# A change to a kernel

A Trainium2 kernel in raw Bass. Each change is traced through the code before it is run; then its result is given, and at the end why.

## The inputs

From the reference program:

~~~python
D_MODEL = 1024
BATCH = 1
SEQ = 128
DEPTH = 1
DEC_BATCH = 1
DEC_SEQ = 512
PAST_LEN = 128
GRID_W = 64
H_ATT = 8
HEAD_DIM = 64
D_ATT = H_ATT * HEAD_DIM
D_HYENA = 512
D_MIX = D_ATT + D_HYENA
D_IN = 3 * D_ATT + 3 * D_HYENA
NA_ROWS = 8
NA_COLS = 16
Q_BLOCK = 128
SHORT_CONV = 3
FILTER_BANDS = 16
EMB_DIM = 1 + 2 * FILTER_BANDS
FILTER_FF = 64
DECAY_TARGET = 1e-2
FAST_DECAY_PCT = 0.3
SLOW_DECAY_PCT = 1.5
MIN_DECAY = math.log(DECAY_TARGET) / SLOW_DECAY_PCT
MAX_DECAY = math.log(DECAY_TARGET) / FAST_DECAY_PCT
N_GROUPS = 4
EXPERTS_PER_GROUP = 4
N_EXPERTS = N_GROUPS * EXPERTS_PER_GROUP
TOP_K = 2
D_EXPERT = 512
N_MOD = 6
EPS = 1e-6
NEG_INF = -1e30
kernel_name = "hybrid_na_hyena_hmoe_diffusion_step"
f32 = jnp.float32
~~~

The reference program's inputs, by name, type and shape:

~~~text
x_prompt: float32 [1, 128, 1024]
x_sample: float32 [1, 512, 1024]
cache_k: float32 [1, 1, 128, 8, 64]
cache_v: float32 [1, 1, 128, 8, 64]
c: float32 [1, 1024]
c_ctx: float32 [1024]
w_ada: float32 [1, 1024, 6144]
b_ada: float32 [1, 6144]
norm1_g: float32 [1, 1024]
w_in: float32 [1, 1024, 3072]
rpb: float32 [1, 8, 15, 31]
conv_w: float32 [1, 3, 1536]
conv_b: float32 [1, 1536]
filt_w1: float32 [1, 33, 64]
filt_b1: float32 [1, 64]
filt_w2: float32 [1, 64, 64]
filt_b2: float32 [1, 64]
filt_w3: float32 [1, 64, 1024]
filt_freq: float32 [1, 64]
hyena_skip: float32 [1, 512]
gnorm_att: float32 [1, 512]
gnorm_hyena: float32 [1, 512]
w_out: float32 [1, 1024, 1024]
norm2_g: float32 [1, 1024]
router_grp_w: float32 [1, 1024, 4]
router_grp_b: float32 [1, 4]
router_exp_w: float32 [1, 1024, 16]
router_exp_b: float32 [1, 16]
w_gate: float32 [1, 16, 1024, 512]
w_up: float32 [1, 16, 1024, 512]
w_down: float32 [1, 16, 512, 1024]
final_g: float32 [1024]
~~~

## The kernel

This version passes the check below. Parts that the changes do not touch are left out, as marked.

~~~python
import math
from contextlib import ExitStack
import numpy as np
import concourse.bass as bass
from concourse import mybir
F32 = mybir.dt.float32
F16 = mybir.dt.float16
F32R = mybir.dt.float32r
I32 = mybir.dt.int32
U32 = mybir.dt.uint32
ALU = mybir.AluOpType
ACT = mybir.ActivationFunctionType
AX = mybir.AxisListType.X
P = 128
D = 1024
KT = D // P
LAT, CTX = 512, 128
TOK = LAT + CTX
NT = TOK // P
CT = NT - 1
H, DH = 8, 64
CH = 512
CB = CH // P
GRID_W, NA_ROWS, NA_COLS = 64, 8, 16
ROWS = LAT // GRID_W
FF, EMB = 64, 33
# ... lines 27 to 36 left out
QW = 1024
# ... lines 38 to 47 left out
PAIRS = H // 2
def heads(v):
    return 2 * v, 2 * v + 1
STEPS = PAIRS * NT + 9
FILL = {2: [("wh", 0, 0)], 3: [("wh", 1, 0)], 4: [("wh", 2, 0)], 5: [("wh", 3, 0)], 6: [("wh", 0, 1)],
        7: [("wa", 0, 0)], 8: [("wa", 0, 1)], 9: [("wh", 1, 1)], 10: [("wh", 2, 1)], 11: [("wa", 1, 0)],
        12: [("wa", 1, 1), ("h2", 0)], 13: [("wh", 3, 1)], 14: [("wh", 4, 0)], 15: [("wa", 2, 0)],
        16: [("wa", 2, 1), ("h2", 1)], 17: [("wh", 4, 1)], 19: [("wa", 3, 0)], 20: [("wa", 3, 1)],
        21: [("wa", 4, 0)], 22: [("wa", 4, 1)]}
ROUTE_BEHIND_VALUES = {PAIRS * NT: 2}
ROUTER_STEP = 9
LOGITS_AT = {13: 0, 17: 1, 21: 2}
ROUTE_LAST_STEP = PAIRS * NT + 2
SUMS = [f for v in range(STEPS) for f in FILL.get(v, ()) if f[0] != "h2"]
LATE_STEP = PAIRS * NT + 1
ADDED = {f: i + 1 for i, f in enumerate(SUMS)}
def fillers_out(v):
    if v == LATE_STEP:
        return []
    return (FILL[v - 1] if v == LATE_STEP + 1 else []) + FILL.get(v, [])
def stat_of(v):
    return v // PAIRS - 1 if v > PAIRS and v % PAIRS == 2 and v // PAIRS <= NT else None
PHASES = (2, 0, 3, 1)
def psum_jobs():
    jobs = []
    turn = [0, 0]
    def add(name, eng, bank=None):
        if bank is None:
# ... lines 76 to 130 left out
            for cb in range(CB):
                add(("inv", cb), "dve")
            add(("invp",), "dve")
        else:
            add(("hst",), "dve")
    for t in range(NT):
        add(("V", t), "act")
    add(("ada", 2), "dve", 7)
    add(("nk",), "act")
    for v in range(-1, STEPS):
        if v + 1 < PAIRS * NT:
            for u in heads(v + 1):
                add(("s", u), "dve", u % 2)
        if stat_of(v) is not None:
            add(("ast", stat_of(v)), "dve", 7)
        if v == ROUTER_STEP:
            add(("rsh",), "dve", 7)
        for f in FILL.get(v, ()):
            if f[0] == "h2":
                add_route(f[1])
            else:
                add(f, "dve", 5 + turn[1] % 2)
                turn[1] += 1
        if 1 <= v <= PAIRS * NT and v % PAIRS == 0:
            add(("o", v // PAIRS - 1), "dve", 4)
        if v in ROUTE_BEHIND_VALUES:
            add_route(ROUTE_BEHIND_VALUES[v])
        if v in LOGITS_AT:
            add(("rt", LOGITS_AT[v]), "dve", 7)
        if v == ROUTE_LAST_STEP:
            add(("xrT", NT - 1, 0), "act", 0)
            add(("xrT", NT - 2, 0), "act", 2)
            add(("xrT", NT - 2, 1), "dve", 3)
            add(("xrT", NT - 1, 1), "act", 4)
            add(("rp", NT - 2), "act", 7)
            add(("rp", NT - 1), "act", 1)
            add(("rt", NT - 2), "dve", 7)
            add(("rt", NT - 1), "dve", 1)
        if 0 <= v < PAIRS * NT:
            for u in heads(v):
                add(("pt", u), "act", 2 + u % 2)
    add(("rank",), "dve", 7)
    add(("total",), "dve", 6)
    return jobs
JOBS = psum_jobs()
JOB = {name: i for i, (name, _, _) in enumerate(JOBS)}
ORD = {}
LATER = {("ast", NT - 1): ("wa", NT - 1, 0), ("mcol",): ("xT", 0), ("kf", 1, 0, 1): ("hy", 0, 0),
         **{("hy", 0, cb): ("hy", 0, cb + 1) for cb in range(CB - 1)}}
for _name, _bank, _eng in JOBS:
    if _name not in LATER.values():
        while _name is not None:
            ORD[_name] = 1 + sum(1 for n in ORD if JOBS[JOB[n]][2] == _eng)
            _name = LATER.get(_name)
LOADS = [(("ada", 0, 0), 0), (("ada", 0, 1), 1), (("ada", 0, 2), 2), (("ada", 0, 3), 3), (("win", WVH), 0),
         (("win", WX1), 1), (("win", WX0), 2), (("ada", 1, 0), 3), (("ada", 1, 1), 3), (("ada", 1, 2), 0),
         (("win", WQ), 1), (("tables",), 3), (("ada", 1, 3), 2), (("win", WK), 2), (("ada", 2, 0), 1), (("win", WV), 1),
         (("ada", 2, 1), 3), (("ada", 2, 2), 2), (("ada", 2, 3), 3), (("wout", 0), 1), (("wout", 1), 2)]
CHUNKS = [c for c, _ in LOADS]
IN_SLOT = [s for _, s in LOADS]
NRING = 4
# ... lines 192 to 197 stand in the diff
WIN_KB = [[167, 171, 133.5, 125], [182, 186, 190, 194], [167, 171, 140, 178],
          [188, 192, 167, 171], [178, 182, 188, 192], [0, 4, 8, 12]]
HYROW = range(3)
HALF = LAT // 2
FORWARD = 2 * 4 * P
TABLES = FORWARD + 2 * 2 * 2 * HALF
FRONT = 3 * P
def last_jobs():
    out = []
    for c in CHUNKS:
        if c[0] == "ada":
            out.append(("ada", c[1]) if c[2] == ADA_PARTS - 1 else None)
        elif c[0] == "tables":
            out.append(("inv", CB - 1))
        elif c[0] == "wout":
            out.append(("wa", NT - 1, c[1]))
        elif c[1] in HY:
            out.append(("hyp", HY.index(c[1]), 1))
        else:
            out.append({WQ: ("qp", 1), WK: ("kp", 1), WV: ("V", NT - 1)}[c[1]])
    return out
LAST_JOB = last_jobs()
def program(nc, a, outs):
    ctx = ExitStack()
    with ctx:
        def sb(name, shape, dt=F32):
            return ctx.enter_context(nc.sbuf_tensor(name, shape, dt))
        def sem(name):
            return ctx.enter_context(nc.semaphore(name))
        bank = [ctx.enter_context(nc.psum_tensor(f"bank{i}", [P, 512], F32)) for i in range(8)]
        KB = 256
        def part(name, kb, shape, dt=F32R):
            if not kb:
                with nc.sbuf_tensor(name, shape, dt) as t:
                    return t
            with nc.sbuf_tensor(name + "_before", [P, int(kb * KB)], F32), nc.sbuf_tensor(name, shape, dt) as t:
                return t
        xgTh, xgTl = part("xgTh", 92, [P, KT, P]), part("xgTl", 96, [P, KT, P])
        hidTh, hidTl = part("hidTh", 100, [P, FE // P, P]), part("hidTl", 102, [P, FE // P, P])
        last_hidTh, last_hidTl = part("last_hidTh", 108, [P, FE // P, P]), part("last_hidTl", 110, [P, FE // P, P])
        selT = [part(f"selT{s}", 84 + 2.5 * s, [P, TOK]) for s in range(KEPT)]
        yH = [part(f"yH{s}", kb, [P, D]) for s, kb in enumerate((56, 92))]
        yL = [part(f"yL{s}", kb, [P, D]) for s, kb in enumerate((60, 96))]
        hT = part("hT", 84, [P, KT, TOK], F32)
        hTh, hTl = part("hTh", 64, [P, KT, TOK]), part("hTl", 84, [P, KT, TOK])
        WP = [[part(f"WP{c}{r}", kb, [P, QW]) for r, kb in enumerate(kbs)] for c, kbs in enumerate(WIN_KB)]
        WH = part("WH", 128, [P, HALVES, 4, QW])
        slot_kb = [0, 16, 32, 48, 164, 180]
        slot = [part(f"slot{i}", kb, [P, 4 * QW], F32)[:, :] for i, kb in enumerate(slot_kb)]
        WL = [part(f"WL{i}", kb, [P, 4, QW]) for i, kb in enumerate(slot_kb)]
        first_gate = part("first_gate", 106, [P, 4 * QW], F32)[:, :]
        first_gate_low = part("first_gate_low", 106, [P, 4, QW])
        big = sb("big", [P, 198 * KB])
        def at(kb, *shape):
            n = int(np.prod(shape))
            v = big[:, int(kb * KB):int(kb * KB) + n]
            if len(shape) == 1:
                return v
            names = "abcd"[:len(shape)]
            return v.rearrange(f"p ({' '.join(names)}) -> p {' '.join(names)}",
                               **{x: s for x, s in zip(names[1:], shape[1:])})
        x = at(64, NT, D)
# ... lines 260 to 269 left out
        xn = at(178, NT, D)
# ... lines 271 to 295 left out
        gt1 = at(178, 2, D)
        G2 = at(84, 2, D)
        SH2 = [at(92, D), at(96, D)]
        wtmp = at(167, 2, 512)
        h2 = at(56, 2, D)
        xrT, last_xrT = at(12, KT, P), at(0, KT, P)
        sq_out = at(102, 512).bitcast(mybir.dt.bfloat16)
        xg = at(84, 2, D)
        hid = at(104, FE)
        sil = at(106, FE)
        yout = at(108, 2, D)
        gt2 = at(116, 2, D)
        fg = at(124, D)
        yab = at(16, NT, 2, D)
        sqd = at(147, D)
# ... lines 311 to 333 left out
        iota = sb("iota", [P, P + 1], F16)
        tid = sb("tid", [P, NT], F16)
        choice = dftp[:, 1:3, :].rearrange("p a b -> p (a b)")[:, 0:NT * NE * 2].bitcast(F16)\
            .rearrange("p (c t n) -> p c t n", t=NT, n=NE)
        pair = sb("pair", [P, 2, 5, NT], F16)
        zeros = dftp[:, 0, :]
        slot_w = sb("slot_weight", [P, 2])
        last_tok = sb("last_slot_token", [P, KEPT])
        rw = sb("rw", [P, KT, NG + NE])
        rb = sb("rb", [P, NG + NE])
        rwm = at(145, 2, KT, QUAD)
        rparts = at(171, 2, P)
        fold4 = sb("fold_quarters", [P, NG + NE])
        rbm = sb("shifted_router_bias", [P, 2, NG + NE])
        mcol2 = sb("mcol2", [P, 2, KT, 2])
        rshift = sb("router_shift", [2, NG + NE])
        ss = sb("ss", [P, 8, NT])
        rmx = at(144.75, 4)
        nmx = at(144.765625, 4)
        rsum = at(144.78125, 4)
        rinv = at(144.796875, 4)
        lg = at(197, NT, NG + NE)
        SETS = NG + 1
        lsets = at(197, NT * SETS, NG)
        first_of, second_of = at(151, NT, SETS, NG), at(151.5, NT, SETS, NG)
        keys, rest_val = at(152, NT * SETS, NG), at(152.5, NT * SETS, NG)
        either, A2 = at(153, NT, NE), at(153.5, NT, NE)
        max1, max2, low = at(154, NT * SETS, 1), at(154.125, NT * SETS, 1), at(154.25, NT * SETS, 1)
        g_arg, g_exp = at(154.375, NT, NG), at(154.5, NT, NG)
        e_diff, e_prod = at(154.625, NT, SETS), at(154.75, NT, NG)
        e_arg, e_exp, g_sum, e_inv = (at(154.875 + i / 32, NT, 1) for i in range(4))
        most = at(155.125, 1)
        rankm = at(162.5, NT, NE)
        wts = at(163, 2, NT)
        w_first, w_rest = (dftp[:, :, :].rearrange("p a b -> p (a b)")[:, c:c + NT * NE].rearrange("p (t n) -> p t n", n=NE)
                           for c in (P + NT * NE * 2, 3 * P))
        over = sb("over", [1, 1], I32)
        rsh = sb("rsh", [P, 2, NT])
        sel = at(160, 2, NT, P // 2).bitcast(F16)
        idx = at(196, 2, 2).bitcast(I32)
        sidx = at(196.5, 2).bitcast(I32)
        m_dram = nc.dram_tensor("m_scratch", [2, 6 * D], F32).ap()
        h2_dram = nc.dram_tensor("h2_scratch", [TOK, D], F32).ap()
        rs_dram = nc.dram_tensor("r_scratch", [2, NG + NE], F32).ap()
        y_dram = nc.dram_tensor("y_scratch", [2 * TOK, D], F32).ap()
        hTh_ok, hTl_ok = sem("hT_high_ok"), sem("hT_low_ok")
        wp_high, wp_low = sem("w_in_high_ok"), sem("w_in_low_ok")
        pe_full = sem("pe_bank_full")
        drained = {"act": sem("act_bank_drained"), "dve": sem("dve_bank_drained")}
        chunk_in = [sem(f"chunk_in{i}") for i in range(NRING)]
        in_mlp, in_w3, iota_ok, dec_ok, in_cond, in_small, in_x, in_base, in_ctx = (
            sem(n) for n in ("in_mlp", "in_w3", "channel_numbers_ok", "decay_ok", "in_cond", "in_small", "in_x", "in_base", "in_ctx"))
        in_dft, in_fwd, in_cols = sem("in_dft"), sem("in_forward_table"), sem("in_cols")
        x_in = [sem(f"x_tile_in{t}") for t in range(NT)]
        mcol_ok = sem("mcol_ok")
        b_in = [sem(f"b_ada_in{i}") for i in range(ADA_GROUPS)]
        m_out = [sem("m_row_out1"), sem("m_row_out2")]
        ada_used, scond_ok = sem("ada_chunk_used"), sem("scond_cleared")
        w3n_ok = sem("w3_negated")
        gt1_in, g2_in, sh2_in, tail_in = sem("gt1_in"), sem("g2_in"), sem("sh2_in"), sem("tail_in")
        act_chain, dve_chain, pool_chain = sem("act_chain"), sem("dve_chain"), sem("pool_chain")
# ... lines 395 to 401 stand in the diff
        y_ok = sem("y_ok")
        hyo_ok, hsq_ok, hg_ok = sem("hyo_ok"), sem("hsq_ok"), sem("hyena_gained")
# ... lines 404 to 410 stand in the diff
        n_rt, h2_ok = sem("n_rt"), sem("h2_ok")
# ... lines 412 to 417 stand in the diff
        hy_rt, x1_ok = sem("hyena_root"), sem("last_x1_ok")
        assigned, shifted = sem("assigned"), sem("ranks_shifted")
        g2_done = sem("gain2_done")
        gather_go = sem("gather_go")
        sel_ok, idx_full, idx_ok = sem("sel_ok"), sem("idx_full"), sem("idx_ok")
        xg_in = [sem("xg_in0"), sem("xg_in1")]
        high_ok = [sem(f"weight_high_ok_{w}") for w in ("gate", "up", "down")]
        low_ok = [sem(f"weight_low_ok_{w}") for w in ("gate", "up", "down")]
        used = [sem(f"weight_used_{w}") for w in ("gate", "up", "down")]
        xgT_full, xh_ok, xl_ok = sem("xgT_full"), sem("xgT_high_ok"), sem("xgT_low_ok")
        sil_ok, hid_ok = sem("silu_ok"), sem("hid_ok")
        hidT_full, hh_ok, hl_ok = sem("hidT_full"), sem("hidT_high_ok"), sem("hidT_low_ok")
        y_out = [sem("y_out0"), sem("y_out1")]
        yab_in = [[sem(f"results_in{t}{k}") for k in range(2)] for t in range(NT)]
        f_mul, f_sum, both_ok = sem("sum_gated"), sem("sum_full"), sem("results_added")
        sidx_ok, dest_ok = sem("scatter_idx_ok"), sem("dest_ok")
        parts_ok, first_w_full, slot_w_ok = sem("weight_parts_ok"), sem("first_slot_weights_full"), sem("slot_weight_ok")
        table_zero, selT_ok = sem("table_zero"), sem("last_selection_ok")
        zeros_ok = sem("zeros_ok")
        yH_ok, yL_ok = sem("last_high_ok"), sem("last_low_ok")
        x_final = sem("x_final")
        g2row_in, pn_ok = sem("g2row_in"), sem("probs_normed")
        x1_sq = sem("x1_squared")
        osq_ok, osum_ok, hsum_ok = sem("osq_ok"), sem("osum_ok"), sem("hsum_ok")
        stores_ok = sem("stores_ok")
        mcol2_in, rwm_ok, rshift_out, rshift_in = (sem(n) for n in ("mcol2_in", "modulated_router_ok", "router_shift_out",
                                                                   "router_shift_in"))
        x1_half = sem("last_x1_half_squared")
        strip_ok, fold_ok = sem("strip_ok"), sem("fold_ok")
        y_cp = sem("y_copied")
        f_rt, f_ok, f_out = sem("f_rt"), sem("f_ok"), sem("f_out")
        def full(eng, *name):
            eng.wait_ge(pe_full, JOB[name] + 1)
            return bank[JOBS[JOB[name]][1]]
        def have(eng, *name):
            eng.wait_ge(drained[JOBS[JOB[name]][2]], ORD[name])
        def drain(ins, *name):
            return ins.then_inc(drained[JOBS[JOB[name]][2]], 1)
        def wait_past(eng, sema, count):
            if not isinstance(count, int) or count > 0:
                eng.wait_ge(sema, count)
        def win_high(act, c, r):
            i = PROJ[c][1]
            act.wait_ge(chunk_in[IN_SLOT[i]], ARRIVED[i])
            act.copy(WP[c][r][:, :], slot[IN_SLOT[i]][:, r * QW:(r + 1) * QW]).then_inc(wp_high, 1)
        def win_low(dve, c, r):
            i = PROJ[c][1]
            dve.wait_ge(wp_high, 4 * c + r + 1)
            dve.tensor_tensor(WL[IN_SLOT[i]][:, r, :], slot[IN_SLOT[i]][:, r * QW:(r + 1) * QW],
                              WP[c][r][:, :].bitcast(F32), ALU.subtract).then_inc(wp_low, 1)
        def expert_steps(eng, p, step):
            for m in range(3):
                step(p, m // 2, m % 2, m)
            with eng.Fori(1, pairs - 2) as i:
                step(p, i, 1)
                step(p, i + 1, 0)
            for m in range(NE - 3, NE + 1):
                step(p, m // 2, m % 2, m)
        def kept(p, m):
            return isinstance(p, int) and m in (NE - 1, NE)
        def turned_hidden(n):
            return (last_hidTh, last_hidTl) if isinstance(n, int) and n == NE else (hidTh, hidTl)
        def kept_bank(s, h):
            return bank[(5, 0)[s] + h][:, :]
        def quarter(n, s, w, r):
            home = first_gate if isinstance(n, int) and n + w == 0 else slot[ESLOT[3 * s + w]]
# ... lines 484 to 489 stand in the diff
            if u % H == H - 1:
                full(eng, "o", u // H)
            else:
                eng.wait_ge(pv_ok, u // H * (H - 1) + u % H + 1)
        def turned_to(b):
            return last_xrT if b == NT - 1 else xrT
        def turned_half(eng, copy, b, g):
            bk = full(eng, "xrT", b, g)
            if 1 <= b < NT - 1:
                full(eng, "rp", b - 1)
            drain(copy(turned_to(b)[:, 4 * g:4 * g + 4, :].rearrange("p a b -> p (a b)"), bk[:, :]), "xrT", b, g)
        def turned_x(act, b):
            for g in range(2):
                turned_half(act, act.copy, b, g)
        def chunk_src(c):
            if c[0] == "tables":
                return a["dft"][:, 0:TABLES]
            if c[0] == "ada":
                return a["w_ada"][c[2] * 2 * P:(c[2] + 1) * 2 * P, c[1] * AW:(c[1] + 1) * AW].rearrange("(k p) n -> p k n", p=P)
            w = {"win": a["w_in"], "wout": a["w_out"]}[c[0]]
            return w[:, c[1] * 512:(c[1] + 1) * 512].rearrange("(k p) n -> p k n", p=P)
        def chunk_view(i):
            if CHUNKS[i][0] == "tables":
                return slot[IN_SLOT[i]][:, 0:TABLES].rearrange("p (k n) -> p k n", n=512)
            return slot[IN_SLOT[i]].rearrange("p (k n) -> p k n", n=AW if CHUNKS[i][0] == "ada" else 512)
        pairs = NE // 2
        block = ctx.enter_context(nc.Block())
        @block.sync
        def _(sp):
            sp.dma_start(net, a["net"]).then_inc(in_mlp, 16)
            sp.dma_start(mw3.rearrange("p a n -> p (a n)"), a["w3"]).then_inc(in_w3, 16)
            def load_chunk(i):
                before = [j for j in range(i) if IN_SLOT[j] == IN_SLOT[i]]
                if before:
                    c = CHUNKS[before[-1]]
                    if c[0] == "ada" and c[2] < ADA_PARTS - 1:
                        sp.wait_ge(ada_used, c[1] * (ADA_PARTS - 1) + c[2] + 1)
                    else:
                        full(sp, *LAST_JOB[before[-1]])
                src = chunk_src(CHUNKS[i])
                if len(src.shape) == 2:
                    src = src.rearrange("p (k n) -> p k n", n=512)
                sp.dma_start(chunk_view(i), src).then_inc(chunk_in[IN_SLOT[i]], 16)
            load_chunk(0)
            load_chunk(1)
            for t in range(NT):
                sp.dma_start(x[:, t, :], a["x"][t * P:(t + 1) * P, :]).then_inc(x_in[t], 16)
            for kt in range(2):
                sp.dma_start(K[:, kt, 0].rearrange("p b n -> p (b n)"),
                             a["dft"][:, TABLES + kt * 2 * CH:TABLES + (kt + 1) * 2 * CH]).then_inc(in_fwd, 16)
            load_chunk(2)
            load_chunk(3)
            sp.dma_start(dftp[:, :, :], a["dftp"]).then_inc(in_dft, 16)
            for i in range(4, NCH - 1):
                load_chunk(i)
            full(sp, "V", NT - 1)
            sp.dma_start(x, a["x"].rearrange("(t p) n -> p t n", p=P)).then_inc(in_x, 16)
            load_chunk(NCH - 1)
            sp.wait_ge(zeros_ok, 1)
            sp.dma_start(y_dram.rearrange("(p a) (b n) -> p (a b) n", p=P, n=P),
                         zeros.unsqueeze(1).broadcast_to([P, 2 * TOK * D // P // P, P])).then_inc(table_zero, 16)
            sp.wait_ge(m_out[1], 64)
            for c in range(2):
                for kind, row in enumerate((4, 3)):
                    sp.dma_start(mcol2[:, kind, :, c:c + 1],
                                 m_dram[c:c + 1, row * D:(row + 1) * D].rearrange("a (k p) -> p k a", p=P),
                                 allow_slow_non_contiguous=True).then_inc(mcol2_in, 16)
            have(sp, "rsh")
            sp.dma_start(rs_dram, rshift[:, :]).then_inc(rshift_out, 16)
            sp.wait_ge(rshift_out, 16)
            for c in range(2):
                sp.dma_start(rbm[:, c, :], rs_dram[c:c + 1, :].rearrange("a n -> (a n)").partition_broadcast(P))\
                    .then_inc(rshift_in, 16)
            wg, wu, wd = a["w_gate"], a["w_up"], a["w_down"]
            def load_weights(j, e, s, ended=None):
                if ended is not None:
                    sp.wait_ge(used[j], ended * 4)
                w, n = (wg, wu, wd)[j], 512 if j < 2 else 1024
                src = w[bass.ds(e, 1), :, :] if not isinstance(e, int) else w[e:e + 1, :, :]
                src = src.rearrange("a (k p) n -> p (a k) n", p=P)
                home = first_gate if isinstance(e, int) and e + j == 0 else slot[ESLOT[3 * s + j]]
                sp.dma_start(home.rearrange("p (k n) -> p k n", n=n), src)\
                  .then_inc(ew_in[3 * s + j], 16)
# ... lines 573 to 583 stand in the diff
            load_weights(2, 0, 0)
            sp.wait_ge(last_h2_out, 16)
# ... lines 586 to 597 stand in the diff
                ahead(i * 2 + 2, 0)
                load_weights(2, i * 2 + 1, 1, i * 2)
            with sp.Fori(1, pairs // 2) as i:
                two_ahead(i)
            for c in range(2):
                sp.dma_start(gt2[:, c, :], m_dram[c:c + 1, 5 * D:6 * D].rearrange("a n -> (a n)")
                             .partition_broadcast(P)).then_inc(tail_in, 16)
            sp.dma_start(fg, a["fg"].partition_broadcast(P)).then_inc(tail_in, 16)
            with sp.Fori(pairs // 2, pairs - 1) as i:
                two_ahead(i)
            ahead(NE - 1, 1)
            for e in (NE - 2, NE - 1):
                load_weights(2, e, e % 2, e - 1)
            sp.wait_ge(xgT_full, NE * 2)
            sp.dma_start(toks, a["toks"]).then_inc(tail_in, 16)
            def load_results():
                table = y_dram.rearrange("(k t p) n -> p t k n", k=2, p=P)
                for t in range(NT):
                    for k in range(2):
                        sp.dma_start(yab[:, t, k], table[:, t, k]).then_inc(yab_in[t][k], 16)
            sp.wait_ge(used[1], (NE - 1) * 4)
            sp.wait_ge(used[0], NE * 4)
            for s in range(2):
                sp.wait_ge(y_out[s], (pairs - 1) * 16)
            load_results()
            def store_tiles(again):
                for t in range(NT):
                    sp.wait_ge(f_ok, again * NT + t + 1)
                    sp.dma_start(outs["y"][t * P:(t + 1) * P, :], yab[:, t, 1, :]).then_inc(f_out, 16)
            store_tiles(0)
            sp.wait_ge(route_ok, 1)
            v = sp.value_load(over[0:1, 0:1])
            with sp.If(v > 0):
                sp.wait_ge(f_out, 16 * NT)
                with sp.Fori(1, NT + 1) as t:
                    with sp.Fori(0, pairs) as i:
                        for s in range(2):
                            load_expert(i * 2 + s, s, (t * pairs + i) * 2 + (s - 1))
                sp.wait_ge(used[2], (NT + 1) * (NE * 4))
                sp.wait_ge(stores_ok, 1)
                load_results()
                store_tiles(1)
                sp.wait_ge(f_out, 2 * 16 * NT)
            sp.wait_ge(f_out, 16 * NT)
            sp.wait_ge(kv_out, 32)
        @block.gpsimd
        def _(pool):
            n_chain = [0]
            def link(ins):
                n_chain[0] += 1
                ins.then_inc(pool_chain, 1)
                pool.wait_ge(pool_chain, n_chain[0])
            pool.memset(scond[:, :, :], 0.0).then_inc(scond_ok, 1)
            link(pool.memset(ident[:, :], 0.0))
            link(pool.affine_select(out=ident[:, :], in_=ident[:, :], compare_op=ALU.not_equal, fill=1.0,
                                    base=0, pattern=[[-1, P]], channel_multiplier=1))
            pool.iota(dec[:, NT - 1, :], pattern=[[1, CH]], base=0, channel_multiplier=0,
                      allow_small_or_imprecise_dtypes=True).then_inc(iota_ok, 1)
            link(pool.memset(ones[:, :], 1.0))
            link(pool.memset(ones16[:, :], 1.0))
# ... lines 658 to 674 left out
            def rows_of(dst, c, v, s_in):
                pool.dma_start(dst, m_dram[c:c + 1, v * D:(v + 1) * D].rearrange("a n -> (a n)")
# ... lines 677 to 707 left out
            for v in range(-1, STEPS):
# ... lines 709 to 714 left out
                for f in FILL.get(v - 1, ()):
# ... lines 716 to 720 left out
                if v % PAIRS == 3 and 0 <= v // PAIRS - 2 < NT - 1:
                    store_h2(v // PAIRS - 2)
# ... lines 723 to 740 left out
            def one_pass(p):
# ... lines 742 to 744 left out
                if not isinstance(p, int):
                    for s in range(2):
                        pool.wait_ge(y_out[s], (p + 1) * (pairs * 16))
            def step(p, i, s, m=None):
                n = (i + p * pairs) * 2 + s
                if m is None or m + 2 < NE:
# ... lines 751 to 770 left out
        def _(act):
# ... lines 772 to 932 left out
            def exps(u):
# ... lines 934 to 938 left out
                act.activation(pr[:, u % 4, 0:n], sc[:, u % 4, 0:n], ACT.Exp, bias=nmx[:, u % 4:u % 4 + 1], scale=-1.0,
                               accum_out=rsum[:, u % 4:u % 4 + 1]).then_inc(p_ok, 1)
# ... lines 941 to 943 left out
                if u >= 2:
                    wait_pv(act, u - 2)
                drain(act.copy(PT[:, u % 2, 0:nk, :].rearrange("p a b -> p (a b)"), b[:, 0:nk * P]), "pt", u)
            def att_squares(b):
                have(act, "o", b)
                act.activation(osq, oraw[:, b % 2], ACT.Square).then_inc(osq_ok, 1)
            def x1_square(b):
                act.wait_ge(wt2_ok, ADDED[("wa", b, 1)])
                act.activation(sq_out, x[:, b, :], ACT.Square, scale=1.0 / 32.0,
                               accum_out=ss[:, 0, b:b + 1]).then_inc(x1_sq, 1)
            def last_x1_square(half, dst, done):
                act.wait_ge(x1_ok, half + 1)
                act.activation(sq_out[:, half * 512:(half + 1) * 512], x[:, NT - 1, half * 512:(half + 1) * 512], ACT.Square,
                               scale=1.0 / 32.0, accum_out=dst).then_inc(done, 1)
            act.wait_ge(hrt, 1)
            act.activation(ss[:, 6, :], ss[:, 5, :], ACT.Sqrt, scale=1.0 / CH, bias=epsb[:, :]).then_inc(hy_rt, 1)
            for v in range(-1, STEPS):
                if v + 1 < PAIRS * NT:
                    for u in heads(v + 1):
                        exps(u)
                b = v // PAIRS - 1
                if v > PAIRS and v % PAIRS == 1:
                    if b < NT:
                        att_squares(b)
                    if 0 <= b - 1 < NT - 1:
                        x1_square(b - 1)
                    elif b - 1 == NT - 1:
                        last_x1_square(0, ss[:, 7, 0:1], x1_half)
                        turned_half(act, act.copy, NT - 1, 0)
                        turned_half(act, act.copy, NT - 2, 0)
                        last_x1_square(1, ss[:, 0, NT - 1:NT], x1_sq)
                        turned_half(act, act.copy, NT - 1, 1)
                if v > PAIRS and v % PAIRS == 2 and b == NT:
                    act.wait_ge(x1_half, 2)
                    act.wait_ge(x1_sq, NT)
                    act.activation(ss[:, 1, NT - 1:NT], ss[:, 0, NT - 1:NT], ACT.Sqrt, bias=ss[:, 7, 0:1]).then_inc(n_rt, 1)
                elif v > PAIRS and v % PAIRS == 2 and 0 <= b - 1 < NT:
                    act.wait_ge(x1_sq, b)
                    act.activation(ss[:, 1, b - 1:b], ss[:, 0, b - 1:b], ACT.Sqrt, bias=epsb[:, :]).then_inc(n_rt, 1)
                if stat_of(v) is not None:
                    have(act, "ast", b)
                    act.activation(ss[:, 4, b:b + 1], ss[:, 3, b:b + 1], ACT.Sqrt, scale=1.0 / CH, bias=epsb[:, :])\
                        .then_inc(att_rt, 1)
                for f in FILL.get(v, ()):
                    if f[0] == "h2":
                        turned_x(act, f[1])
                if v in ROUTE_BEHIND_VALUES:
                    turned_x(act, ROUTE_BEHIND_VALUES[v])
                if 0 <= v < PAIRS * NT:
                    for u in heads(v):
                        probs_turned(u)
            for b in (NT - 2, NT - 1):
                bk = full(act, "rp", b)
                drain(act.copy(rparts[:, b % 2, :], bk[:, 0:P]), "rp", b)
            def rest_of_routing():
                act.wait_ge(route_e, 1)
                act.activation(g_exp, g_arg, ACT.Exp).then_inc(route_a, 1)
                act.wait_ge(route_e, 2)
                act.activation(e_exp, e_arg, ACT.Exp).then_inc(route_a, 1)
                act.wait_ge(last_h2_out, 16)
# ... lines 1004 to 1011 stand in the diff
            def rows_high(n):
                for g in range(2):
                    act.wait_ge(xgT_full, n * 2 + (g + 1))
                    act.copy(xgTh[:, 4 * g:4 * g + 4, :].rearrange("p a b -> p (a b)"), bank[g][:, :]).then_inc(xh_ok, 1)
            def results(n, s):
                act.wait_ge(used[2], n * 4 + 4)
                wait_past(act, y_out[s], (n - s) * 8)
                act.activation(yout[:, s, 0:512], bank[5][:, :], ACT.Copy, scale=1.0 / W_SCALE)
                act.activation(yout[:, s, 512:1024], bank[6][:, :], ACT.Copy, scale=1.0 / W_SCALE).then_inc(y_cp, 1)
            def step(p, i, s, m=None):
                n = (i + p * pairs) * 2 + s
                if m == 0:
                    high_parts(1, n, s, None, 0)
                elif m == 1:
                    high_parts(1, n, s, used[0], (n - 1) * 4)
                elif m != NE:
                    high_parts(1, n, s, used[2], (n - 2) * 4)
                if m != NE:
                    act.wait_ge(used[0], n * 4 + 4)
                    wait_past(act, hid_ok, n)
                    act.activation(sil, bank[2][:, :], ACT.Silu).then_inc(sil_ok, 1)
                if m != 0:
                    if m != NE or not kept(p, m):
                        hidden_high(n)
                    if m != NE:
                        high_parts(2, n - 1, 1 - s, used[0], n * 4)
                if m == 0:
                    high_parts(0, n + 1, 1 - s, used[1], n * 4, range(3))
                if m is None or m + 1 < NE:
                    rows_high(n + 1)
                    high_parts(0, n + 1, 1 - s, used[1], n * 4, range(3 if m == 0 else 0, 4))
                if m == NE - 1:
                    high_parts(2, n, s, used[1], n * 4)
                if kept(p, m):
                    if m == NE - 1:
                        hidden_high(NE)
                    kept_high(n - 1, 1 - s)
                elif m != 0:
                    results(n - 1, 1 - s)
            def hidden_high(n):
                act.wait_ge(hidT_full, n)
                if isinstance(n, int) and n == NE:
                    act.wait_ge(y_out[0], (pairs - 1) * 16)
                act.copy(turned_hidden(n)[0][:, :, :].rearrange("p a b -> p (a b)"), bank[4][:, :]).then_inc(hh_ok, 1)
            def kept_high(n, s):
                act.wait_ge(used[2], n * 4 + 4)
                for h in range(2):
                    act.activation(yH[s][:, h * 512:(h + 1) * 512], kept_bank(s, h), ACT.Copy, scale=1.0 / W_SCALE).then_inc(yH_ok, 1)
            full(act, "rt", NT - 1)
            def one_pass(p, then=None):
                wait_past(act, used[2], p * (NE * 4))
                high_parts(0, p * NE, 0, None, 0)
                if then is not None:
                    then()
                rows_high(p * NE)
                act.wait_ge(route_ok, 1)
                expert_steps(act, p, step)
            def roots(again):
                for t in range(NT):
                    act.wait_ge(x_final, again * NT + t + 1)
# ... lines 1072 to 1085 left out
        def _(dve):
# ... lines 1087 to 1278 left out
            def scores(u):
                b = full(dve, "s", u)
                n = P * (1 + len(key_tiles(u // H)))
                if u >= 4:
                    dve.wait_ge(p_ok, u - 3)
# ... lines 1284 to 1289 left out
            def normed(u):
                n = P * (1 + len(key_tiles(u // H)))
                c = slice(u % 4, u % 4 + 1)
                dve.wait_ge(p_ok, u + 1)
# ... lines 1294 to 1326 left out
            def modulated(b):
                dve.wait_ge(wt2_ok, ADDED[("wa", b, 1)])
# ... lines 1329 to 1375 left out
            for v in range(-1, STEPS):
                if v + 1 < PAIRS * NT:
                    for u in heads(v + 1):
                        scores(u)
                b = v // PAIRS - 1
                if b == NT - 1 and v % PAIRS == 2:
# ... lines 1382 to 1387 left out
                if stat_of(v) is not None:
                    stat(b)
                if v + 1 < PAIRS * NT:
                    for u in heads(v + 1):
                        normed(u)
                if stat_of(v) is not None:
                    dve.wait_ge(att_rt, b + 1)
                    link(dve.reciprocal(rsh[:, 0, b:b + 1], ss[:, 4, b:b + 1]))
                if v > PAIRS and v % PAIRS == 1 and b < NT:
                    out_sums(b)
                if v > PAIRS and v % PAIRS == 2 and 0 <= b - 1 < NT and b != NT - 1:
# ... lines 1399 to 1421 left out
                if 1 <= v <= PAIRS * NT and v % PAIRS == 0:
# ... lines 1423 to 1485 left out
            def step(p, i, s, m=None):
                n = (i + p * pairs) * 2 + s
                more = m is None or m + 2 < NE
# ... lines 1489 to 1506 left out
                following = m is None or m + 1 < NE
# ... lines 1508 to 1540 left out
            def kept_low(s):
                for h in range(2):
                    half = slice(h * 512, (h + 1) * 512)
                    dve.wait_ge(yH_ok, 2 * s + h + 1)
                    dve.scalar_tensor_tensor(out=yL[s][:, half], in0=kept_bank(s, h), scalar=1.0 / W_SCALE,
                                             in1=yH[s][:, half].bitcast(F32), op0=ALU.mult, op1=ALU.subtract).then_inc(yL_ok, 1)
# ... lines 1547 to 1581 left out
            def one_pass(p, then=None):
                for s in range(2):
                    slots_of(p * NE + s, s, s, 4 if then is None else 1)
                for s in range(2):
                    numbers(p * NE + s, s, then is None)
                if then is not None:
# ... lines 1588 to 1590 left out
                if then is not None:
                    low_parts(0, 0, 0, range(1, 2))
                rows_low(p * NE)
                if then is not None:
# ... lines 1595 to 1599 left out
            def gated(t, again):
                for h in range(2):
                    half = slice(h * 512, (h + 1) * 512)
                    dve.wait_ge(f_sum, 2 * (again * NT + t) + h + 1)
                    dve.tensor_tensor(yab[:, t, 1, half], bank[SUM_BANKS[t][h]][:, :], gt2[:, t // CT, half],
# ... lines 1605 to 1613 left out
            def final(again):
                for t in range(NT):
# ... lines 1616 to 1619 left out
                    elif t > 0:
# ... lines 1621 to 1646 left out
        def _(pe):
# ... lines 1648 to 1659 left out
            def chunk(c):
                i = CHUNK[c]
                pe.wait_ge(chunk_in[IN_SLOT[i]], ARRIVED[i])
                return slot[IN_SLOT[i]]
            def turn(out, src):
                return pe.transpose(out, src, ident[:, :])
# ... lines 1666 to 1679 left out
            for layer in range(2):
                src, k, w, n = (zf, EMB, w12[0:EMB, 0, :], FF) if layer == 0 else (mh[0], FF, w12[:, 1:3, :], P)
                w = w if layer == 0 else w.rearrange("p a b -> p (a b)")
                for i, (lo, hi) in enumerate(((0, LAT), (LAT, TOK))):
# ... lines 1684 to 1686 left out
                    close(pe.matmul(b[0:n, 0:hi - lo], w, src[0:k, lo:hi], start=True, stop=True))
# ... lines 1688 to 1750 left out
            def split_group(out, terms, c=None):
                for k, (l, r) in enumerate(terms):
                    if c is not None and k % 2 == 0:
# ... lines 1754 to 1851 left out
            def scores(v):
                b, pair = v // PAIRS, v % PAIRS
# ... lines 1854 to 1873 left out
            def values(v):
                b, pair = v // PAIRS, v % PAIRS
# ... lines 1876 to 1896 left out
            def turn_x(b, g):
                if b < NT - 1:
                    pe.wait_ge(wt2_ok, ADDED[("wa", b, g)])
# ... lines 1900 to 1927 left out
            def mixed(f):
                kind, b, n = f
                W = chunk(("wout", n)).rearrange("p (k n) -> p k n", n=512)
                src, k0 = (attT, 0) if kind == "wa" else (hyoT, CB)
                if kind == "wa":
                    pe.wait_ge(att_ok, b + 1)
                bk = open_bank(*f)
                close(group(bk[:, :], [(src[:, cb, b * P:(b + 1) * P], W[:, k0 + cb, :]) for cb in range(CB)]))
            pe.wait_ge(hg_ok, CB)
            pe.wait_ge(in_small, 80)
            for v in range(-1, STEPS):
                if v + 1 < PAIRS * NT:
                    scores(v + 1)
                if stat_of(v) is not None:
# ... lines 1942 to 1944 left out
                for f in FILL.get(v, ()):
# ... lines 1946 to 1949 left out
                if 1 <= v <= PAIRS * NT:
# ... lines 1951 to 1964 left out
                if 0 <= v < PAIRS * NT:
# ... lines 1966 to 1990 left out
            def step(p, i, s, m=None):
# ... lines 1992 to 2010 left out
                if m is None or m + 2 < NE:
                    numbers(n + 2, s)
                if m is None or m + 1 < NE:
                    turn_rows(n + 1, 1 - s)
                if m != 0:
# ... lines 2016 to 2019 left out
                    for f in range(FE // P):
# ... lines 2021 to 2023 left out
                        for half in range(2):
                            cols = slice(half * 512, (half + 1) * 512)
                            ins = products(kept_bank(1, half) if held else bank[5 + half][:, :], tuple(v[:, f, :] for v in turned_hidden(n)),
                                           (WH[:, high_half(2, 1 - s), f, cols], WL[ESLOT[3 * (1 - s) + 2]][:, f, cols]),
# ... lines 2028 to 2035 left out
            def one_pass(p):
                for s in range(2):
                    numbers(p * NE + s, s, 2 if isinstance(p, int) else 5)
                if isinstance(p, int):
# ... lines 2040 to 2043 left out
                if isinstance(p, int):
# ... lines 2045 to 2050 left out
            def sums(again):
                pe.wait_ge(selT_ok, KEPT + again)
                for t in range(NT):
# ... lines 2054 to 2058 left out
                    for half, out in halves:
                        pe.matmul(out, ident[:, :], yab[:, t, 0, half], start=True, stop=False)
                    for s in range(KEPT):
                        for h, (half, out) in enumerate(halves):
                            pe.wait_ge(yL_ok, 2 * s + h + 1)
                            pe.matmul(out, selT[s][:, rows], yH[s][:, half], start=False, stop=False)
                            ins = pe.matmul(out, selT[s][:, rows], yL[s][:, half], start=False, stop=s == KEPT - 1)
# ... lines 2066 to 2123 left out
def kernel(**inp):
# ... lines 2125 to 2134 left out
    latent = g["x_sample"][0].reshape(ROWS, CT, NA_COLS, D).transpose(1, 0, 2, 3).reshape(LAT, D)
# ... lines 2136 to 2166 left out
    shapes = {"y": (TOK, D), "k": (CTX, CH), "v": (CTX, CH)}
# ... lines 2168 to 2171 left out
    ys = y[:LAT].reshape(CT, ROWS, NA_COLS, D).transpose(1, 0, 2, 3).reshape(1, LAT, D)
    kv = (1, 1, CTX, H, DH)
    return y[LAT:].reshape(1, CTX, D), ys, r["out_k"].reshape(kv), r["out_v"].reshape(kv)
~~~

## The check

Each version is built for the chip and then run in the instruction-level simulator with its race detector on. The run must end, and the outputs must be finite and agree with the reference within bounds. A version can fail by a data race, a semaphore race, a deadlock, NaN or inf, wrong values, a read of memory that it has not written, or a refusal by the build. The simulator fills memory that was never written with NaN and refuses most reads of bytes that still belong to an earlier tile.

## Change 1, to the kernel above

~~~diff
--- before.py
+++ after.py
@@ -192,6 +192,7 @@
 NCH = len(CHUNKS)
 CHUNK = {c: i for i, c in enumerate(CHUNKS)}
 ARRIVED = [16 * IN_SLOT[:i + 1].count(IN_SLOT[i]) for i in range(NCH)]
+EARLY_HALF = {"up0": 1, "gate1": 0, "gate2": 1}
 ESLOTS = 6
 ESLOT = [1, 2, 0, 3, 4, 5]
 PROJ = [(w, CHUNK[("win", w)]) for w in HY + [WQ, WK, WV]]
@@ -395,7 +396,6 @@
         consts_ok = sem("consts_ok")
         cond_ok = sem("cond_ok")
         sin_arg, sin_ok = sem("sin_arg"), sem("sin_ok")
-        filt_ok = sem("filt_ok")
         x_rt, x_rs, xn_ok = sem("x_rt"), sem("x_rs"), sem("xn_ok")
         conv_ok, z_ok = sem("conv_ok"), sem("z_ok")
         tap_ok, sets_ok = sem("conv_tap_ok"), sem("frequency_sets_ok")
@@ -404,7 +404,7 @@
         hrt = sem("h_root")
         kv_out = sem("kv_out")
         tm_ok = sem("bias_ok")
-        mx_ok, p_ok = sem("mx_ok"), sem("p_ok")
+        p_ok = sem("p_ok")
         att_rt = sem("att_root")
         pv_ok = sem("pv_ok")
         wt2_ok = sem("x1_ok")
@@ -412,6 +412,7 @@
         h2_out, last_h2_out = [sem("h2_out0"), sem("h2_out1")], sem("last_h2_out")
         route_e, route_a, route_ok = sem("route_exp_arg"), sem("route_exp_ok"), sem("route_ok")
         ew_in = [sem(f"expert_w_in{i}") for i in range(ESLOTS)]
+        half_in = {name: sem(f"half_in_{name}") for name in EARLY_HALF}
         epsb = sb("epsb", [P, 1])
         turns = sb("frequency_in_turns", [P, 1])
         att_ok = sem("att_ok")
@@ -484,6 +485,8 @@
             return home[:, r * QW:(r + 1) * QW]
         def quarter_low(n, s, w, r):
             return (first_gate_low if isinstance(n, int) and n + w == 0 else WL[ESLOT[3 * s + w]])[:, r, :]
+        def early(name):
+            return (0 if name[:-1] == "gate" else 1), int(name[-1]) % 2
         def high_half(w, s):
             return s if w == 0 else 1 - s
         def wait_pv(eng, u):
@@ -573,11 +576,22 @@
             def load_expert(e, s, ended):
                 for j in range(3):
                     load_weights(j, e, s, ended)
+            def load_half(name, e, half):
+                w, s = early(name)
+                src = (wg, wu)[w][e:e + 1, half * D // 2:(half + 1) * D // 2, :].rearrange("a (k p) n -> p (a k) n", p=P)
+                home = slot[ESLOT[3 * s + w]][:, half * 2 * QW:(half + 1) * 2 * QW]
+                landed = half_in[name] if half == EARLY_HALF[name] else ew_in[3 * s + w]
+                sp.dma_start(home.rearrange("p (k n) -> p k n", n=512), src).then_inc(landed, 16)
             full(sp, "o", NT - 2)
             full(sp, "wh", NT - 1, 1)
             load_weights(0, 0, 0)
-            full(sp, *LAST_JOB[-1])
-            load_weights(1, 0, 0)
+            load_half("up0", 0, 1)
+            load_half("gate2", 2, 1)
+            sp.wait_ge(p_ok, PAIRS * NT * 2)
+            load_half("gate1", 1, 0)
+            full(sp, "wa", NT - 1, 1)
+            load_half("up0", 0, 0)
+            load_half("gate2", 2, 0)
             sp.wait_ge(h2_ok, 2 * NT)
             sp.dma_start(h2_dram[(NT - 1) * P:NT * P, :], h2[:, (NT - 1) % 2, :]).then_inc(last_h2_out, 16)
             full(sp, "rt", NT - 1)
@@ -586,12 +600,13 @@
             sp.wait_ge(h2_out[0], 16 * 2)
             sp.wait_ge(h2_out[1], 16 * 2)
             sp.wait_ge(xg_in[0], 16)
-            for j in range(3):
+            load_half("gate1", 1, 1)
+            for j in range(1, 3):
                 load_weights(j, 1, 1)
             def ahead(e, s):
                 for j in range(2):
                     load_weights(j, e, s, e - 1)
-            ahead(2, 0)
+            load_weights(1, 2, 0, 1)
             def two_ahead(i):
                 ahead(i * 2 + 1, 1)
                 load_weights(2, i * 2, 0, i * 2 - 1)
@@ -1004,8 +1019,16 @@
                 act.wait_ge(h2_out[0], 16 * 2)
                 act.wait_ge(h2_out[1], 16 * 2)
             def high_parts(w, n, s, freed, count, quarters=range(4)):
-                act.wait_ge(ew_in[3 * s + w], (n - s) * 8 + 16)
+                name = f"{('gate', 'up', 'down')[w]}{n}" if isinstance(n, int) else None
+                half = EARLY_HALF.get(name)
+                if half is None:
+                    act.wait_ge(ew_in[3 * s + w], (n - s) * 8 + 16)
                 for r in quarters:
+                    if half is not None and r % 2 == 0:
+                        if r // 2 == half:
+                            act.wait_ge(half_in[name], 16)
+                        else:
+                            act.wait_ge(ew_in[3 * s + w], (n - s) * 8 + 16)
                     if freed is not None:
                         wait_past(act, freed, count + (r + 1))
                     act.copy(WH[:, high_half(w, s), r, :], quarter(n, s, w, r)).then_inc(high_ok[w], 1)
~~~

### Trace

1. Hunks in order.
   - `EARLY_HALF` maps up0 to half 1, gate1 to half 0 and gate2 to half 1.
   - `filt_ok` and `mx_ok` go, and three `half_in` semaphores come.
   - `early(name)` gives (w, s).
   - SP: `load_half` replaces whole loads of up 0, gate 1 and gate 2, on slots 2, 3 and 1. It adds a wait on `p_ok`. `ahead(2, 0)` becomes `load_weights(1, 2, 0, 1)`.
   - ACT: `high_parts` waits per half for the three names.

2. Addresses. `ESLOT = [1, 2, 0, 3, 4, 5]`, and `slot_kb` puts slots 1, 2 and 3 at 16, 32 and 48 KiB, each 16 KiB long.
   - up0 (w=1, s=0) uses slot 2, and its half 1 is 40..48.
   - gate2 (w=0, s=0) uses slot 1, with halves 16..24 and 24..32.
   - gate1 (w=0, s=1) uses slot 3, with halves 48..56 and 56..64.
   - gate0 goes to `first_gate` at 106, so slot 1 holds no expert weight before gate2.

3. Shapes. The source is `[1, 512, 512]`, which becomes `[128, 4, 512]`. The home is 2*QW = 2048 columns, viewed as 4 by 512. k = 0..3 fills quarters 0 and 1, and k = 4..7 fills quarters 2 and 3. That matches `r // 2 == half` on ACT.

4. Do the early halves of slots 1 and 2 overwrite W_out still in use?
   - `LOADS` ends with `(("wout", 0), 1), (("wout", 1), 2)`. In `mixed`, "wa" reads k 0..3 and "wh" reads k 4..7 (`k0 = CB`).
   - Half 1 is therefore read only by "wh". `FILL` puts the last of these, ("wh", 4, 1), at step 17, after ("wh", 4, 0) at 14.
   - `full(sp, "wh", NT - 1, 1)` stands before both early loads. PE matmuls complete in order, so the count covers every earlier job.
   - Half 0 of each slot follows `full(sp, "wa", NT - 1, 1)`, the step-22 job, which also covers ("wa", 4, 0). Those lines close the overwrite.

5. Does gate1 half 0 at 48..56 hit live data?
   - SP waits `p_ok >= PAIRS * NT * 2` = 40. `exps` increments once per u, and u runs 0..39, so 40 means that every exp has read `sc`.
   - DVE `scores` waits `p_ok, u - 3` before reusing an `sc` buffer, which fits `sc` being what this wait frees.
   - The line that places `sc`, `pr` and neighbours is left out, so their address is not settled here. `h2 = at(56, 2, D)` occupies 56..64, outside the early half.
   - gate1 half 1 comes after the `h2_out` waits and `xg_in[0]`, where the whole gate1 load stood before.

6. Could SP's new wait deadlock? The 40th exp is issued at v = 18. The SP operations held behind the wait are expert weights and the last h2 store, and no printed attention line needs them. It ends.

7. ACT's per-half waits.
   - up0, m=0: r=0 waits `ew_in[1] >= 16`, met by half 0; r=2 waits `half_in["up0"] >= 16`.
   - gate1 is called with `range(3)` and then `range(3, 4)`. r=0 waits `half_in["gate1"]`, r=2 waits `ew_in[3] >= (1-1)*8+16` = 16, and r=3 follows r=2's wait.
   - gate2 at m=1: r=0 waits `ew_in[0] >= 2*8+16` = 32, and r=2 waits `half_in["gate2"]`.
   - In the Fori loops n is not an int, so the name is None and the old wait stands. Totals per slot stay at 16 per load, so later thresholds agree. DVE's `low_parts` body is left out.

8. Are increments of one semaphore now in flight together? Each `ew_in` that a half load raises is taken in turn.
   - `ew_in[1]`: up0 half 0, then up2 through `load_weights(1, 2, 0, 1)`, which waits `used[1] >= 4`. Expert 0's up has been consumed, so its load had landed. Ordered.
   - `ew_in[3]`: gate1 half 1, then gate3 behind `used[0] >= 8`. Ordered.
   - `ew_in[0]`: `load_weights(0, 0, 0)` adds 16 for gate0. Then `load_half("gate2", 2, 0)`, half 0 not being the early half, takes `landed = ew_in[0]` and adds another 16. Nothing between them on SP waits for gate0 to land.

9. Does another chain order gate0's landing before gate2 half 0 is issued?
   - The waits between are `p_ok >= 40` and `full(sp, "wa", NT - 1, 1)`. The first comes from ACT exps, the second from PE.
   - The printed consumer of `ew_in[0] >= 16` is `high_parts(0, p * NE, 0, None, 0)` in ACT's `one_pass`. That stands after `full(act, "rt", NT - 1)`, and ("rt", NT - 1) is added to the jobs at step `ROUTE_LAST_STEP` = 22, behind the exps. So neither SP wait implies gate0's arrival.
   - Previously gate2 was loaded by `ahead(2, 0)`, whose `ended` of 1 gave `sp.wait_ge(used[0], 4)`. That tied it to expert 0's gate being consumed, and this guard went with the removed call.

10. Consequence. ACT's wait for gate0 is `ew_in[0] >= (0-0)*8+16` = 16.
   - The DMA page of the Trainium skill says that completion is not FIFO per issuing engine, that each engine posts its own +1, and that two DMAs in flight sharing a semaphore can fill each other's count.
   - Eight engines of gate0 plus eight of gate2 half 0 give 16 while gate0 is partly absent. The wait can thus be met by different increments.
   - Both DMAs sit on the SP queue, but queue order is not completion order.
   - In simulated time gate0 starts at about step 17, well before, so the values read would likely be right. The fault is in the ordering.

11. Does the kernel elsewhere rely on such sharing? Printed code avoids it: `x_in` per tile, `yab_in` per tile and k, `chunk_in` behind job waits, and `mcol2_in` fed by several copies, whose wait is not printed. No printed place has a partial wait with a later unguarded DMA on the same semaphore.

12. Remaining places. `filt_ok` and `mx_ok` do not occur in the printed lines; unseen lines cannot be checked. One semaphore more in net is a small growth. `early` gives ("gate" → 0, "up" → 1) and the expert's parity, as used.

13. Weighing. Addresses, halves and counts hold, apart from the unseen occupant of 48..56. The fault followed to the end is `ew_in[0]`: gate0's wait at 16 can be filled by gate2's late half, since `used[0] >= 4` no longer precedes that load. A detector working on ordering would report it on every schedule, unless it treats DMAs of one queue as completing in order. The forecast is a semaphore race.

Verdict before the run: it fails with a semaphore race (chance of passing: 30 in 100).

### Result

The version failed with a semaphore race.

~~~text
SemaphoreRace: Activation (I-1525) waits for semaphore $174 expert_w_in0 >= 16, which can be met by SP (I-116) (incremented it to 16) and also by SP (I-123) (incremented it to 32): on hardware the wait may pass after either.
~~~

## Trying a fix

Steps 8 to 10 already found this fault. `expert_w_in0` is `ew_in[0]`; SP I-116 is gate0's load, bringing it to 16, and I-123 is `load_half("gate2", 2, 0)`, bringing it to 32. Activation I-1525 is the gate0 wait in `high_parts`. The late load needs gate0's landing before it.

~~~diff
--- before.py
+++ after.py
@@ -592,4 +592,5 @@
             full(sp, "wa", NT - 1, 1)
             load_half("up0", 0, 0)
+            sp.wait_ge(ew_in[0], 16)
             load_half("gate2", 2, 0)
             sp.wait_ge(h2_ok, 2 * NT)
~~~

An uncounted increment is safe when ordered after the increments that the wait counted, and SP now issues gate2's late half only after gate0's full 16. Nothing else on `ew_in[0]` is in flight then, and gate0's DMA needs nothing from SP to land, so no deadlock arises. Totals stay the same, and `ew_in[1]` and `ew_in[3]` keep their `used` guards. The remaining risk is the occupant of 48..56 KiB, whose line is left out. Chance of passing: 87 in 100.

The patched version passed the check.

The run confirms that waiting for gate0's 16 on SP orders gate2's late half behind it; the patched version was not run on a chip. The patch cures the fault. It gives up the overlap of gate0's load with that half, and SP holds the last `h2` store behind the same wait. The early halves keep their places. No other printed place needs mending, and no race showed at 48..56.

## Why change 1 failed

The deciding rule is on the Trainium skill's DMA page: two DMAs in flight on one semaphore can fill each other's count, and completion is not FIFO per issuing engine. The page records stale reads on trn2 from this, so on a chip the gate0 copy could read stale weights (not run). Before the change, `used[0] >= 4` in `ahead(2, 0)` protected the wait by putting gate2's load after gate0's use.

The trace in hindsight. The cause was reached, and the forecast of a semaphore race was right. Steps 8 to 10 decided it, and they hold. Recounted: 40 exps by v = 18, waits 16 and 32, one semaphore more in net. Step 5 left open the unseen occupant of 48..56, and step 12 the unseen uses of `filt_ok` and `mx_ok`; the patched version keeps both edits: that it builds settles the two names, and its run settles the occupant for the simulator only. Step 6 lists too little behind SP's new wait: the loads of `gt2`, `fg`, `toks` and the results and the output stores stand behind it too; its conclusion that the run ends holds. In step 10 "would likely be right" is an estimate, not run. The trace named no second fault, and the run of the patched version showed none.

To carry over. When a load is issued earlier and its old wait goes, check every wait on its semaphore below the new total: if an earlier load on it is not known to have landed, wait for that load before issuing the new one, give it its own semaphore, or wait for the full sum.
